# A change to a kernel

A Trainium2 kernel in raw Bass. Each change is traced through the code before it is run; then its result is given, and at the end why.

## The inputs

From the reference program:

~~~python
D_MODEL = 1024
BATCH = 1
SEQ = 128
DEPTH = 2
DEC_BATCH = 1
DEC_SEQ = 256
PAST_LEN = 128
GRID_W = 64
D_CONV = 512
CONV_K = 31
N_HEADS = 8
QK_NOPE = 64
QK_ROPE = 32
QK_DIM = QK_NOPE + QK_ROPE
V_DIM = 64
Q_LORA = 256
KV_LORA = 128
N_GROUPS = 4
EXPERTS_PER_GROUP = 4
N_EXPERTS = N_GROUPS * EXPERTS_PER_GROUP
TOP_K_IN_GROUP = 2
D_EXPERT = 256
ROPE_BASE = 10000.0
Q_BLOCK = 128
EPS = 1e-6
IN_W = 2 * D_CONV + Q_LORA + KV_LORA + QK_ROPE + 2 * D_MODEL
kernel_name = 'hybrid_conv_mla_hmoe_diffusion_step'
~~~

The reference program's inputs, by name, type and shape:

~~~text
x_prompt: float32 [1, 128, 1024]
x_sample: float32 [1, 256, 1024]
cache_ckv: float32 [1, 2, 128, 128]
cache_krope: float32 [1, 2, 128, 32]
c: float32 [1, 1024]
c_ctx: float32 [1024]
w_ada: float32 [2, 1024, 6144]
b_ada: float32 [2, 6144]
norm1: float32 [2, 1024]
w_in: float32 [2, 1024, 3488]
q_lora_norm: float32 [2, 256]
w_uq: float32 [2, 256, 768]
kv_lora_norm: float32 [2, 128]
w_ukv: float32 [2, 128, 1024]
q_norm: float32 [2, 96]
k_norm: float32 [2, 96]
w_o: float32 [2, 512, 1024]
conv_dw: float32 [2, 31, 512]
conv_dw_b: float32 [2, 512]
conv_ln_g: float32 [2, 512]
conv_ln_b: float32 [2, 512]
w_pw2: float32 [2, 512, 1024]
w_out: float32 [2, 1024, 1024]
norm2: float32 [2, 1024]
w_group: float32 [2, 1024, 4]
b_group: float32 [2, 4]
w_expert: float32 [2, 1024, 16]
b_expert: float32 [2, 16]
w1: float32 [2, 16, 1024, 256]
w3: float32 [2, 16, 1024, 256]
w2: float32 [2, 16, 256, 1024]
~~~

## The kernel

This version passes the check below. Parts that the changes do not touch are left out, as marked.

~~~python
from contextlib import ExitStack
import numpy as np
import concourse.bass as bass
from concourse import mybir
F32 = mybir.dt.float32
I32 = mybir.dt.int32
F32R = mybir.dt.float32r
ALU = mybir.AluOpType
ACT = mybir.ActivationFunctionType
AX_X = mybir.AxisListType.X
P = 128
LAYERS = 2
D = 1024
KD = D // P
# ... lines 15 to 22 left out
TAPS = 31
HALF = TAPS // 2
H, NOPE, ROPE, VD = 8, 64, 32, 64
QK = NOPE + ROPE
NF = ROPE // 4
QL, KVL = 256, 128
LAT_W = QL + KVL + ROPE
SMALL = 296
GROUPS, EPG = 4, 4
EXPERTS = GROUPS * EPG
FE = 256
EPS = 1e-6
U_CTX = HALF
U_LAT = HALF + CTX + HALF
U_W = U_LAT + LAT + HALF
Z_W = U_W - 2 * HALF
Z_LAT = CTX + HALF
UNIT = 2048
SLOTS = 6
ADA_UNITS = 6 * D * KD // UNIT
# ... lines 43 to 49 stand in the diff
COND_AT = 32 - 2
# ... lines 51 to 57 stand in the diff
            out += [("first", b), ("first", FIRST_STEPS + b)]
            if b < 2:
                out.append(("lat", b))
        out.append(("glu", 0))
        for c in range(1, KC):
            out += [("glu", c), next(ada)]
        out += [("uq", 0), ("ukv", 0)]
    else:
        out = [next(ada) for _ in range(ADA_AHEAD)] + [("lat", 0), ("lat", 1), next(ada)]
        for c in range(KC):
            out += [("glu", c), next(ada)]
        out += [("uq", 0), ("ukv", 0)]
    for c in range(KD):
        out += [("gate", c)] + [next(ada) for _ in range(GATE_ADAS[l][c])]
    nxt = iter(range(ADA_FIRST))
    for name in ("wo", "pw2"):
        for c in range(2):
            out += [(name, c), ("next", next(nxt))]
# ... lines 76 to 83 stand in the diff
PRE_BASE = [sum(PRE_UNITS[:l]) for l in range(LAYERS + 1)]
PAIR = 2
PAIRS = GROUPS // PAIR
PAIR_EXPERTS = PAIR * EPG
PAIR_UNITS = 3 * PAIR_EXPERTS
SPLIT = [e for e in PRE[0] if e[0] in ("lat", "glu", "gate", "wo", "pw2", "wout")]
SPLIT_AT = {e: n for n, e in enumerate(SPLIT)}
PRE_SPLITS = len(SPLIT)
EARLY_SPLITS = SPLIT_AT[("wo", 0)]
MOE_PLACES = 4
def place_of(n):
    if SPLIT_AT[("gate", 0)] <= n < EARLY_SPLITS:
        return (n - SPLIT_AT[("gate", 0)]) % 2
    return (n - EARLY_SPLITS + 2) % 3 if n >= EARLY_SPLITS else n % 3
def pair_stream():
    out = [("up", 0, 0), ("up", 0, 1)]
    for e in range(PAIR_EXPERTS - 1):
        out += [("up", e + 1, 0), ("up", e + 1, 1), ("down", e, 0)]
    return out + [("down", PAIR_EXPERTS - 1, 0)]
STREAM = pair_stream()
STREAM_AT = {e: n for n, e in enumerate(STREAM)}
_FIELDS = [("b_ada", 48), ("norm1", KD), ("norm2", KD), ("dw", KC * TAPS), ("dw_b", KC), ("ln_g", KC),
# ... lines 106 to 125 left out
def pair_steps(last):
# ... lines 127 to 138 left out
    return [(kind, n) for kind, n in out
            if not last or kind not in ("gather", "weights") and not (kind == "split" and n >= PAIR_UNITS)]
def adas_after(l, kind, c):
    n = PRE_AT[l][(kind, c)] + 1
    out = []
    while n < PRE_UNITS[l] and PRE[l][n][0] in ("ada", "next"):
# ... lines 145 to 175 left out
def pre_jobs():
    jobs = []
    def add(name, index, taker, bank=None):
        if bank is None:
            bank = add.next
            add.next = (add.next + 1) % add.banks
        jobs.append((name, index, bank, taker))
    add.next, add.banks = 1, ADA_BANK
# ... lines 184 to 210 left out
    for kind, n in attention_steps():
        if kind == "scores":
            add("s", n, "act", SCORE_BANKS[n % 3])
        elif kind == "turn":
            add("pT", n, "act" if n % 2 else "dve", TURN_BANKS[n % 3])
        elif kind == "weigh" and n % TT == TT - 1:
            add("oT", n // TT, "dve", 5 + n // TT % 2)
    add.next, add.banks = 0, ADA_BANK
# ... lines 219 to 221 left out
    for c in range(KD):
        add("pw2", c, "dve")
    for c in range(KD):
        if c == KD - 1:
            add("lrow", 0, "act", 2)
        add("wout", c, "dve", c % 2)
        if 2 <= c < HROW_EARLY + 2:
            add("hrow", c - 2, "dve", 5 + c % 2)
    add("ss", 1, "act", 3)
    add("lg", 0, "dve", 4)
    for c in range(HROW_EARLY, KD):
        add("hrow", c, "dve", 5 + c % 2 if c < KD - 1 else 0)
    add("rank", 0, "dve", 3)
    return jobs
JOBS = pre_jobs()
JOB = {(n, i): k for k, (n, i, _, _) in enumerate(JOBS)}
FULL_JOBS = [j for j in JOBS if j[0] != "o"]
FULL = {(n, i): k for k, (n, i, _, _) in enumerate(FULL_JOBS)}
TAKEN = {}
# ... lines 241 to 249 stand in the diff
    with ctx:
        def sem(name):
            return ctx.enter_context(nc.semaphore(name))
        def up32(n):
            return (n + 31) // 32 * 32
        where = [up32(nc.sbuf_base)]
        names = set()
        def place(name, n, dt=F32, at=None):
            assert name not in names
            names.add(name)
            if at is None:
                at = region(n)
            return nc.alloc_sbuf_tensor_at(name, [P, n], dt, offset=at)[:, :]
        def region(n):
            at = where[0]
            where[0] = up32(at + 4 * n)
            return at
        def v3(a, c):
            return a.rearrange("p (c n) -> p c n", c=c)
        ring = place("ring", SLOTS * UNIT)
# ... lines 270 to 274 left out
        ada_rows_at = region(ADA_COLS)
        ada_rows = place("ada_rows", ADA_COLS, at=ada_rows_at)
        places_sum = place("places_sum", PAIR * P, F32R, at=ada_rows_at)
        assert PAIR * P <= ADA_COLS
        mod = v3(place("mod", 48 * 2), 48)
# ... lines 280 to 285 left out
        assert TT * P + TT * 5 <= Z_W
# ... lines 287 to 291 left out
        counts = place("counts", 2 * LAYERS + 1, I32)
        rounds, before = counts[0:1, 0:LAYERS], counts[0:1, LAYERS:2 * LAYERS + 1]
# ... lines 294 to 306 left out
        assert CONV_PARTS * TOK + QUADS * Z_W <= CONV_DIAG * TOK and TAPS * QUAD <= 3 * TOK
        conv_at = region(KC * (U_W + Z_W) + 16)
        hrow_lo = v3(place("hrow_lo", TT * D, F32R, at=conv_at), TT)
        srow = v3(place("srow", 2 * P, F32R, at=conv_at + 4 * TT * D), 2)
        assert TT * D + 2 * P <= KC * (U_W + Z_W) + 16
# ... lines 312 to 320 left out
        o_at = q_at + 4 * UNIT
        assert o_at + 4 * UNIT <= k_at + 4 * KT * H * QK
        places_at = region(4 * UNIT)
        qT = v3(place("qT", H * TOK, at=places_at), H)
        kT = v3(place("kT", H * KEYS, at=places_at + 4 * H * TOK), H)
        w_hi = [place(f"w_hi{n}", UNIT, F32R, at=places_at + 4 * 2 * UNIT * n) for n in range(2)]
        w_lo = [place(f"w_lo{n}", UNIT, F32R, at=places_at + 4 * (2 * n + 1) * UNIT) for n in range(2)]
        w_hi.append(place("w_hi2", UNIT, F32R, at=o_at))
        w_lo.append(place("w_lo2", UNIT, F32R, at=q_at))
        w_hi.append(place("w_hi3", UNIT, F32R, at=v_at))
        w_lo.append(place("w_lo3", UNIT, F32R, at=h_hi_at + 4 * KD * TOK))
        work_at = region(3 * TOK + 2 * TOK + KEYS + 1024)
        hrow_hi = v3(place("hrow_hi", TT * D, F32R, at=work_at), TT)
        shift_flat = place("shift_parts", KD * SHIFT_ROWS, F32R, at=work_at + 4 * TT * D)
# ... lines 335 to 350 left out
        assert 2 * KD * PAIR * P <= KD * TOK + UNIT
        hs = v3(place("hs", 2 * FE, at=gates_at + 4 * (KD * TOK + UNIT)), 2)
        hm = v3(place("hm", 2 * FE, at=gates_at + 4 * (KD * TOK + UNIT + 2 * FE)), 2)
        moe_at = h_hi_at
        y_hi = [place("y_hi0", D, F32R, at=gates_at + 4 * 2 * KD * PAIR * P), place("y_hi1", D, F32R, at=moe_at)]
        y_lo = [place("y_lo0", D, F32R, at=q_at + 4 * 2 * UNIT), place("y_lo1", D, F32R, at=moe_at + 4 * D)]
        assert 2 * KD * PAIR * P + D <= KD * TOK + UNIT and 2 * UNIT + D + FE <= (TT + KT) * H * QK
        hT_hi = place("hT_hi", 2 * FE, F32R, at=moe_at + 4 * 2 * D).rearrange("p (s c n) -> p s c n", s=2, c=2)
        hT_lo = [v3(place("hT_lo0", FE, F32R, at=q_at + 4 * (2 * UNIT + D)), 2),
                 v3(place("hT_lo1", FE, F32R, at=moe_at + 4 * (KD * TOK + UNIT + TT * PAIR * P)), 2)]
        pickT = [place("pickT0", TOK, F32R, at=moe_at + 4 * (2 * D + 2 * FE)),
                 place("pickT1", TOK, F32R, at=work_at + 4 * TT * D)]
        assert 2 * D + 2 * FE + TOK <= KD * TOK and TT * D + TOK <= 3 * TOK + 2 * TOK + KEYS + 1024
        pick = v3(place("pick", TT * PAIR * P, F32R, at=moe_at + 4 * (KD * TOK + UNIT)), TT)
        assert UNIT + TT * PAIR * P + FE <= KD * TOK
        unused = place("unused", TT * LAT_W + ROPE, at=q_at + 4 * 2 * UNIT)
        assert 2 * UNIT + TT * LAT_W + ROPE <= (TT + KT) * H * QK
        assert where[0] <= nc.sbuf_usable_end
# ... lines 369 to 400 left out
        assert at[0] <= SMALL
# ... lines 402 to 412 left out
        assert rt_at[0] <= KT * ROPE
# ... lines 414 to 421 left out
        def pf(name):
            a, b = FIELD[name]
            return par[:, a:b]
        route_w = pf("route_w").rearrange("p (c n) -> p c n", c=KD)
        dw = pf("dw").rearrange("p (c n) -> p c n", c=KC)
        def slot(s, n=1):
            return ring[:, s * UNIT:(s + n) * UNIT]
# ... lines 429 to 431 left out
        par_loaded = sem("par_loaded")
# ... lines 433 to 440 left out
        adaT_full = sem("adaT_full")
        adaT_taken = sem("adaT_taken")
# ... lines 443 to 491 left out
        routed = sem("routed")
# ... lines 493 to 522 left out
        def rounds_before(eng, l):
# ... lines 524 to 526 left out
            return eng.value_load(before[0:1, l:l + 1], min_val=0, max_val=3 * PAIRS * LAYERS)
# ... lines 528 to 562 left out
        def _(sp):
# ... lines 564 to 567 left out
            for l in range(LAYERS):
# ... lines 569 to 603 left out
            total = rounds_before(sp, LAYERS)
# ... lines 605 to 608 left out
            sp.wait_ge(ckv_stored, 32 * LAYERS)
        @block.gpsimd
        def _(pool):
            pool.dma_start(par, par_in[0]).then_inc(par_loaded, 16)
            for l in range(LAYERS):
                pool.wait_ge(sq_ready, l * 2 * KD + KD)
                settle(pool)
                nc.gpsimd.memset(u[:, :, :], 0.0).then_inc(u_cleared, 1)
                pool.wait_ge(par_loaded, l * 16 + 16)
                pool.wait_ge(loaded, 32)
                nc.gpsimd.tensor_tensor(conv_diag, fold.unsqueeze(1).broadcast_to([P, TAPS, QUAD]),
                                        dw[:, 0, :].unsqueeze(2).broadcast_to([P, TAPS, QUAD]), ALU.mult
                                        ).then_inc(taps_spread, 1)
                wait_taken(pool, l, "latT", 2)
                pool.dma_start(ckv_out[l], ckvT[:, 0:CTX]).then_inc(ckv_stored, 16)
                pool.dma_start(kr_out[l], kr[:, 0, :]).then_inc(ckv_stored, 16)
                for i in range(SCORES):
                    n = CTX if score_of(i)[1] == 0 else LAT + PAST
                    pool.wait_ge(sums_inverted, l * SCORES + (i + 1))
                    nc.gpsimd.tensor_scalar(probs[i % PROBS][:, 0:n], probs[i % PROBS][:, 0:n], row_sum[:, i:i + 1], None,
# ... lines 629 to 634 stand in the diff
            mm = nc.tensor.matmul
            held = []
            def first(ins):
                if held:
                    ins.then_inc(held.pop(0), 1)
                return ins
            def transposes(out, srcs):
                for n, src in enumerate(srcs):
                    m = nc.tensor.transpose(out[:, n * P:(n + 1) * P], src, ident)
                    if n == 0 and len(srcs) > 1:
                        first(m)
                return m
            def product(out, lhs, rhs):
                n = len(lhs)
                for i in range(n):
                    m = mm(out, lhs[i], rhs[i], start=(i == 0), stop=(i == n - 1))
                    if i == 0 and n > 1:
                        first(m)
                return m
            def split_product(out, lhs, rhs, start=True, stop=True, await_chunk=None):
                n = len(lhs)
                for i, ((lh, ll), (rh, rl)) in enumerate(zip(lhs, rhs)):
                    if await_chunk is not None:
                        await_chunk(i)
                    for j, (a, b) in enumerate(((lh, rh), (lh, rl), (ll, rh))):
                        m = mm(out, a, b, start=(start and i == 0 and j == 0), stop=(stop and i == n - 1 and j == 2))
                        if i == 0 and j == 0:
                            first(m)
                return m
            def ada_rows_of(w, u, units):
                w = v3(w, KD)
                at = COND_AT - 2 * u
                for c in range(2):
                    for j in range(4):
                        m = mm(ps[32 * j:32 * j + 32, ADA_BANK, 0:ADA_COLS], condp[:, 2 * j + c, at:at + 32], w[:, 2 * j + c, :],
                               start=(u == 0 and c == 0), stop=(u == units - 1 and c == 1))
                        if c == 0 and j == 0:
                            first(m)
                return m
            def ada_columns(batches):
                pe.wait_ge(ada_taken, batches)
                for c in range(2):
                    m = mm(ps[:, ADA_BANK, c * 32:(c + 1) * 32], ada_rows[:, c * P:(c + 1) * P], fold, start=True, stop=True)
                    if c == 0:
                        first(m)
                m.then_inc(adaT_full, 1)
            pe.wait_ge(loaded, 32)
            pe.wait_ge(condp_ready, 1)
            for l in range(LAYERS):
# ... lines 684 to 694 left out
                def raw_unit(kind, c):
                    at = PRE_AT[l][(kind, c)]
                    pe.wait_ge(w_landed[pre_slot(l, at)], base16 + turns_in(l, at))
                    return slot(pre_slot(l, at))
                def split_unit(kind, c, chunks, width=None):
                    n = SPLIT_AT[(kind, c)]
                    wait_made(pe, base, n)
                    used = chunks * width if width else UNIT
                    hi, lo = (v3(a[place_of(n)][:, 0:used], chunks) for a in (w_hi, w_lo))
                    return lambda a, b: [(hi[:, d, a:b], lo[:, d, a:b]) for d in range(chunks)]
                def pairs(hi, lo, chunks, a, b):
                    return [(hi[:, d, a:b], lo[:, d, a:b]) for d in range(chunks)]
                def first_rows(b, k):
                    if k == 0:
                        pe.wait_ge(adaT_taken, b)
                    m = ada_rows_of(raw_unit("first", k * FIRST_STEPS + b), k, 2)
                    if k == 1:
                        m.then_inc(ada_full, 1)
                    held.append(raw_used)
                def ada(entry):
                    kind, n = entry
                    first_unit, end = ADA_PARTS[kind]
# ... lines 717 to 723 stand in the diff
                    m = ada_rows_of(w, n - first_unit, end - first_unit)
                    if n == end - 1:
                        m.then_inc(ada_full, 1)
                    held.append(raw_used)
                def square_sum():
                    out = begin("ss", 0)
                    for c in range(KD):
                        pe.wait_ge(sq_ready, l * 2 * KD + (c + 1))
                        for j in range(QUADS):
                            m = mm(out[QUAD * j:QUAD * (j + 1), 0:QTOK], ones[:, 0:QUAD],
                                   h[:, c, j * QTOK:(j + 1) * QTOK], start=(c == 0), stop=(c == KD - 1))
                            if c + j == 0:
                                first(m)
                    m.then_inc(psum_full, 1)
                def spread_root():
                    out = begin("spread")
                    pe.wait_ge(root_spread, l + 1)
                    for j in range(QUADS):
                        row = ident[:, QUAD * j:QUAD * j + 1].broadcast_to([P, P])
# ... lines 743 to 760 left out
                if l == 0:
# ... lines 762 to 765 left out
                    ada_columns(1)
                    outs = [begin("lat", t) for t in range(TT)]
                    for b in range(1, FIRST_STEPS):
                        first_rows(b, 0)
                        first_rows(b, 1)
                        ada_columns(b + 1)
# ... lines 772 to 775 left out
                else:
                    square_sum()
                    ada(PRE[l][0])
                    spread_root()
                    for e in PRE[l][1:ADA_AHEAD]:
                        ada(e)
                    outs = [begin("lat", t) for t in range(TT)]
                    for c in range(KD):
                        latent(c, outs)
                        if c == LAT_ADA:
                            for e in adas_after(l, "lat", 1):
                                ada(e)
                tokens = pairs(h_hi, h_lo, KD, 0, TOK)
                for c in range(KC):
# ... lines 790 to 794 left out
                    for e in adas_after(l, "glu", c):
                        ada(e)
# ... lines 797 to 832 left out
                for c in range(KD):
# ... lines 834 to 838 left out
                    for e in adas_after(l, "gate", c):
                        ada(e)
# ... lines 841 to 844 left out
                for n, (name, tiles) in enumerate((("qT", TT), ("kT", KT))):
# ... lines 846 to 850 left out
                    if n == 0:
# ... lines 852 to 855 left out
                        ada_columns(batches_before(l, "ada") + 1)
# ... lines 857 to 862 left out
                def turn_probs(i):
                    hd, t = score_of(i)
                    out = begin("pT", i)
                    if TURN_BANKS[i % 3] == ADA_BANK and i < 3:
                        pe.wait_ge(adaT_taken, batches_before(l, "ada") + 1)
# ... lines 868 to 892 left out
                for kind, n in attention_steps():
                    {"scores": scores, "turn": turn_probs, "weigh": weigh, "wo": wo_ahead}[kind](n)
# ... lines 895 to 902 left out
                for e in adas_after(l, "wo", 0):
                    ada(e)
                def widen(name, n, rhs, await_first=None):
                    w = split_unit(name, n, len(rhs))
                    for c in range(4):
                        out = begin(name, n * 4 + c)
                        if c == 0 and await_first is not None:
# ... lines 910 to 912 left out
                    for e in adas_after(l, name, n):
                        ada(e)
# ... lines 915 to 931 left out
                def behind_wout(c):
# ... lines 933 to 938 left out
                    if c == 6:
# ... lines 940 to 942 left out
                        if l < LAYERS - 1:
                            ada_columns(batches_before(l, "next") + 1)
# ... lines 945 to 950 left out
                    out = begin("lg")
                    wait_taken(pe, l, "lrow")
                    for t in range(TT):
                        mm(out[:, t * NR:(t + 1) * NR], lrow[:, t * P:(t + 1) * P], fold[:, 0:NR],
                           start=(t == 0), stop=False)
                    for st in range(2):
                        n = (TT + st) * NR
                        mm(out[:, n:n + NR], lrow[:, TOK + st:TOK + st + 1].broadcast_to([P, P]), fold[:, 0:NR],
                           start=False, stop=False)
                tokens = pairs(h_hi, h_lo, KD, 0, TOK)
                for c in range(KD):
                    n, half = divmod(c, 2)
                    if half == 0:
                        w = split_unit("wout", n, KD)
                    out = begin("wout", c)
                    split_product(out[:, 0:TOK], w(half * P, (half + 1) * P), tokens,
                                  await_chunk={0: sum_merged, KD - 1: last_row}.get(c)).then_inc(psum_full, 1)
                    if half == 1:
                        held.append(split_used)
# ... lines 970 to 975 stand in the diff
                for t in range(TT):
                    first(mm(out[:, t:t + 1], rs[:, t * P:(t + 1) * P], ones[:, 0:1], start=(t == 0), stop=False))
                pe.wait_ge(sq_ready, l * 2 * KD + 2 * KD)
                for t in range(TT):
                    m = mm(out[:, t:t + 1], h[:, KD - 1, t * P:(t + 1) * P], ones[:, 0:1], start=False, stop=(t == TT - 1))
                m.then_inc(psum_full, 1)
                out = ps_of("lg")
                pe.wait_ge(xa_ready, l * KD + KD)
                for t in range(TT):
                    m = mm(out[:, t * NR:(t + 1) * NR], xa[:, KD - 1, t * P:(t + 1) * P], route_w[:, KD - 1, :],
                           start=False, stop=(t == TT - 1))
# ... lines 987 to 992 stand in the diff
                for t in range(TT):
                    n = TT - t
# ... lines 995 to 1007 stand in the diff
                    for b in range(PAIR):
                        m = product(ps[:, 7, FE + b * n:FE + (b + 1) * n], [pick[:, t, b * P:(b + 1) * P].bitcast(F32) for t in range(TT)],
                                    [cwr[:, t, :] for t in range(TT)])
                    m.then_inc(cwg_full, 1)
                def place_sums(i):
                    pe.wait_ge(pick_ready, i * PAIR + (l + 1) * PAIR)
                    for t in range(TT):
                        m = mm(ps[:, 3, 0:PAIR * P], rms_rows[:, t, :], pick[:, t, :], start=(t == 0), stop=(t == TT - 1))
                        if t == 0:
                            first(m)
                    m.then_inc(ind_full, 1)
                def gather(i, quarter):
                    if quarter >= 2:
                        pe.wait_ge(hg_dve, i * QUARTERS + (quarter - 1))
                    for c in range(2):
                        out = ps[:, 4 + quarter % 2, c * PAIR * P:(c + 1) * PAIR * P]
                        f = 2 * quarter + c
                        for t in range(TT):
                            for part, src in enumerate((hrow_hi, hrow_lo)):
# ... lines 1027 to 1035 left out
                def pair_round(i, leads, last):
                    mbase = pe.snap(splits_before(pe, l, i) + PRE_SPLITS)
                    nxt = pe.snap(i + 1)
# ... lines 1039 to 1081 left out
                    def back(c, b):
# ... lines 1083 to 1085 left out
                        first(mm(out, y_hi[b][:, c * P:(c + 1) * P], pickT[b], start=(b == 0), stop=False))
# ... lines 1087 to 1094 left out
                    for e in range(PAIR_EXPERTS):
# ... lines 1096 to 1104 left out
                        elif not last:
                            pe.wait_ge(pickT_taken, i * PAIR + PAIR)
                            place_sums(nxt)
                            gather(nxt, 0)
                            gather(nxt, 1)
                        down(e)
                    if not last:
                        gather(nxt, 2)
                        gather(nxt, 3)
                        gather_weights(nxt)
# ... lines 1115 to 1119 left out
                    for c in range(BACK_EARLY, KD):
                        bank = BACK_BANKS[c]
                        if not last and bank in (7, 4, 5):
                            if bank == 7:
                                pe.wait_ge(cwg_taken, nxt + 1)
                            else:
                                pe.wait_ge(hg_dve, nxt * QUARTERS + (bank - 1))
# ... lines 1127 to 1130 left out
                    assert not held
# ... lines 1132 to 1140 left out
        def _(act):
# ... lines 1142 to 1154 left out
            for l in range(LAYERS):
# ... lines 1156 to 1162 left out
                def norm():
# ... lines 1164 to 1170 left out
                    af(rs[:, 0:QTOK], ps_of("ss", 0)[:, 0:QTOK], ACT.Sqrt, bias=eps[:, 0:1],
                       scale=1.0 / D).then_inc(taken["act"], 1)
                    hi(1 if l > 0 else 0)
                    for c in range(KD):
                        if l > 0 and c == 0 or l == 0 and c % 2 == 0:
                            act.wait_ge(layer_set, c // 2 + 1 if l == 0 else FIRST_STEPS + l)
                        act.wait_ge(xn_ready, l * KD + (c + 1))
                        for st, (a, b) in enumerate(((0, CTX), (CTX, TOK))):
                            m = af(h_hi[:, c, a:b], h[:, c, a:b], ACT.Identity, bias=mod[:, c, st:st + 1], scale=1.0)
# ... lines 1180 to 1190 left out
                chain(af(unused[:, TT * LAT_W:TT * LAT_W + ROPE], pf("cache_kr"), ACT.Square, accum_out=kr_ss[:, TT:TT + 1]))
# ... lines 1192 to 1228 left out
                af(z[:, 0, :], ps_of("csum")[:, 0:Z_W], ACT.Identity, bias=pf("dw_b")[:, 0:1]).then_inc(taken["act"], 1)
# ... lines 1230 to 1279 left out
                for c in range(KC):
                    m = af(z[:, c, :], z[:, c, :], ACT.Silu, scale=pf("ln_g")[:, c:c + 1], bias=pf("ln_b")[:, c:c + 1])
# ... lines 1282 to 1313 left out
                af(rms, ps_of("ss", 1)[:, 0:TT], ACT.Sqrt, bias=eps[:, 0:1], scale=1.0 / D).then_inc(taken["act"], 1)
# ... lines 1315 to 1335 left out
                def pair_round(i, last):
                    hi = make_hi_of(i)
                    nxt = act.snap(i + 1)
# ... lines 1339 to 1359 left out
                    for kind, n in pair_steps(last):
                        if kind == "gather":
                            if n == 0:
                                sums_placed(nxt)
                            gathered(nxt, n)
                        elif kind != "weights":
                            {"split": hi, "places": places, "gate": silu, "turn": hT, "sum": total}[kind](n)
# ... lines 1367 to 1382 left out
        def _(dve):
# ... lines 1384 to 1408 left out
            def ada_copy(batches):
                dve.wait_ge(ada_full, batches)
                copy(ada_rows, ps[:, ADA_BANK, 0:ADA_COLS]).then_inc(ada_taken, 1)
            def ada_finish(batches, out, bias, units):
                dve.wait_ge(adaT_full, batches)
                src = ps[:, ADA_BANK, 0:64].rearrange("p (c u s) -> p c u s", c=2, s=2)[:, :, 0:units, :]
                vt(out.rearrange("p (u c) s -> p c u s", c=2), src,
                   bias.rearrange("p (u c) -> p c u", c=2).unsqueeze(3).broadcast_to([P, 2, units, 2]), ALU.add
                   ).then_inc(adaT_taken, 1)
            def first_finish(b):
                dve.wait_ge(adaT_full, b + 1)
                src = ps[:, ADA_BANK, 0:64].rearrange("p (c u s) -> p c u s", c=2, s=2)[:, :, 0:2, :]
                out = mod[:, 0:2 * ADA_FIRST, :].rearrange("p (k b c) s -> p b c k s", k=2, c=2)[:, b]
                bias = const[:, C_ADA:C_ADA + 2 * ADA_FIRST].rearrange("p (k b c) -> p b c k", k=2, c=2)[:, b]
                vt(out, src, bias.unsqueeze(3).broadcast_to([P, 2, 2, 2]), ALU.add).then_inc(adaT_taken, 1)
            dve.sem_inc(split_lo, 1)
            dve.sem_inc(x_moe, KD)
            for l in range(LAYERS):
# ... lines 1427 to 1436 left out
                def gain(which, name, a=0, b=KD):
                    return stt(amp[:, which, a:b, :], mod[:, 24 * which + 8 + a:24 * which + 8 + b, :], 1.0,
                               pf(name)[:, a:b].unsqueeze(2).broadcast_to([P, b - a, 2]), ALU.add, ALU.mult)
                def first_gain(b):
                    ada_copy(b + 1)
                    first_finish(b)
                    dve.wait_ge(adaT_taken, b + 1)
# ... lines 1444 to 1457 left out
                else:
                    dve.wait_ge(adaT_taken, batches_before(l, "ada"))
# ... lines 1460 to 1483 left out
                if l > 0:
                    dve.wait_ge(layer_set, FIRST_STEPS + l)
                def below(c):
                    dve.wait_ge(h_hi_done, l * KD + (c + 1))
                    for st, (a, b) in enumerate(((0, CTX), (CTX, TOK))):
                        m = stt(h_lo[:, c, a:b], h[:, c, a:b], mod[:, c, st:st + 1],
# ... lines 1490 to 1504 left out
                mark(copy(kr[:, TT, :], pf("cache_kr")))
# ... lines 1506 to 1509 left out
                def conv_taps(chunks, n):
                    for _ in range(n):
# ... lines 1512 to 1516 left out
                        if tap == 0:
                            wait_taken(dve, l, "glu_a", c)
                            m = vs(z[:, c, :], src, dw[:, c, 0:1], pf("dw_b")[:, c:c + 1], ALU.mult, ALU.add)
# ... lines 1520 to 1528 left out
                for c in range(KC):
# ... lines 1530 to 1535 left out
                    if c == LATT_AFTER:
                        mark(copy(ckvT[:, TOK:KEYS], pf("cache_ckv")))
                        for n in range(3):
                            wait_full(dve, l, "latT", n)
                            part = pf("q_lora")[:, n:n + 1] if n < 2 else pf("kv_lora")
# ... lines 1541 to 1583 left out
                def gain_queries():
                    dve.wait_ge(dve_order, count[0])
                    for t in range(TT):
                        mark(vt(q[:, t, :, :], q[:, t, :, :], bc_row(pf("q_norm"), H), ALU.mult))
# ... lines 1588 to 1597 left out
                def gain_keys():
                    dve.wait_ge(dve_order, count[0])
                    for t in range(KT):
                        mark(vt(k[:, t, :, :], k[:, t, :, :], bc_row(pf("k_norm"), H), ALU.mult))
                steps = [None, divide_queries, gain_queries, lambda: rotate_rows(q), divide_keys, gain_keys,
                         lambda: rotate_rows(k), None]
                for c in range(KD):
                    if steps[c] is not None:
                        steps[c]()
                    conv_taps(KC, CONV_GATES[c])
                    if 8 + c < EARLY_SPLITS:
                        lo(8 + c)
                ada_copy(batches_before(l, "ada") + 1)
                assert sum(taps_done) == KC * TAPS
                wait_full(dve, l, "mean")
                for c in range(KC):
                    m = stt(z[:, c, :], ps_of("mean")[:, 0:Z_W], -1.0 / DC, z[:, c, :], ALU.mult, ALU.add)
                m.then_inc(taken["dve"], 1)
                wait_taken(dve, l, "var")
                chain(nc.vector.reciprocal(rs[:, :], rs[:, :]))
                wait_taken(dve, l, "mean")
# ... lines 1619 to 1626 stand in the diff
                    n = CTX if score_of(i)[1] == 0 else LAT + PAST
                    wait_full(dve, l, "s", i)
                    nc.vector.tensor_reduce(row_max[:, i:i + 1], ps_of("s", i)[:, 0:n], AX_X, ALU.max, negate=True
                                            ).then_inc(max_ready, 1)
                def copy_pT(i):
                    n = CTX if score_of(i)[1] == 0 else LAT + PAST
                    wait_full(dve, l, "pT", i)
                    if i >= TURNED:
                        wait_weighed(dve, l, (i - TURNED) // 2)
                    copy(probsT[:, i % TURNED, 0:n], ps_of("pT", i)[:, 0:n]).then_inc(taken["dve"], 1)
                def invert(i):
                    wait_taken(dve, l, "s", i)
                    nc.vector.reciprocal(row_sum[:, i:i + 1], row_sum[:, i:i + 1]).then_inc(sums_inverted, 1)
                def oT_rest(p):
                    dve.wait_ge(oT_hi_done, l * 4 + (p + 1))
                    lower(oT_lo[:, p, :], ps_of("oT", p)[:, 0:TOK], oT_hi[:, p, :]).then_inc(taken["dve"], 1)
                def lo_half(half):
                    n = EARLY_SPLITS
                    a, b = half * (UNIT // 2), (half + 1) * (UNIT // 2)
# ... lines 1646 to 1670 left out
                shift2 = mod[:, 3 * KD:4 * KD, :]
# ... lines 1672 to 1676 left out
                splits = iter(range(EARLY_SPLITS + 3, PRE_SPLITS))
                for c in range(KD):
# ... lines 1679 to 1681 left out
                    if c % 4 == 3:
                        lo(next(splits))
# ... lines 1684 to 1686 left out
                for c in range(KD):
# ... lines 1688 to 1693 left out
                    if c % 4 == 3:
                        if c == KD - 1:
                            finish_sum(c)
                        lo(next(splits))
# ... lines 1698 to 1703 left out
                for c in range(KD):
                    if l < LAYERS - 1 and c == KD - 2:
                        ada_copy(batches_before(l, "next") + 1)
                    if l < LAYERS - 1 and c == KD - 1:
                        ada_finish(batches_before(l, "next") + 1, mod[:, 0:2 * ADA_FIRST, :],
                                   pf("b_ada")[:, 2 * (ADA_UNITS - ADA_FIRST):2 * ADA_UNITS], ADA_FIRST)
# ... lines 1710 to 1714 left out
                    for st, (a, b) in enumerate(((0, CTX), (CTX, TOK))):
                        m = stt(x[:, c, a:b], ps_of("wout", c)[:, a:b], mod[:, 16 + c, st:st + 1], x[:, c, a:b],
# ... lines 1717 to 1748 left out
                chain(vt(lshift, src[:, TT:TT + 2, :], pf("route_b").unsqueeze(1).broadcast_to([P, 2, NR]), ALU.add))
                for t in range(TT):
                    m = stt(lg[:, t, :], src[:, t, :], inv[:, t:t + 1], lshift[:, min(t, 1), :], ALU.mult, ALU.add)
                m.then_inc(taken["dve"], 1)
                wait_taken(dve, l, "lg")
                g_lg = lg[:, :, 0:GROUPS]
                chain(nc.vector.tensor_reduce(best, g_lg, AX_X, ALU.max))
                one_hot(oh_r[:, 0:TT, :], g_lg, best).then_inc(onehot_ready, 1)
                for c in range(HROW_EARLY, KD):
                    rows_rest(c)
                dve.wait_ge(onehot_ready, l + 1)
                wait_full(dve, l, "rank")
                rank = ps_of("rank")[:, 0:(TT + 1) * 4].rearrange("p (t n) -> p t n", n=4)
                mark(vt(tie, rank[:, 0:TT, :], oh_g, ALU.mult))
                nc.vector.tensor_reduce(most[:, 0:1], rank[:, TT, :], AX_X, ALU.max).then_inc(taken["dve"], 1)
                dve.wait_ge(dve_order, count[0])
                mark(nc.vector.tensor_reduce(pos, tie, AX_X, ALU.add))
                wait_taken(dve, l, "rank")
                chain(vs(most[:, 1:2], most[:, 0:1], float(P), 1.0, ALU.is_gt, ALU.add))
                chain(stt(most[:, 2:3], most[:, 0:1], float(2 * P), most[:, 1:2], ALU.is_gt, ALU.add))
# ... lines 1769 to 1783 stand in the diff
                    for t in range(TT):
                        own = tmp16[:, t * 16:(t + 1) * 16].rearrange("p (e g) -> p e g", e=EPG)
                        mark(vt(own, lg[:, t, GROUPS:NR].rearrange("p (g e) -> p e g", g=GROUPS),
                                oh_g[:, t, :].unsqueeze(1).broadcast_to([P, EPG, GROUPS]), ALU.mult))
                    dve.wait_ge(dve_order, count[0])
                    chain(nc.vector.tensor_reduce(e_own.rearrange("p t e -> p (t e)"),
                                                  tmp16.rearrange("p (n g) -> p n g", g=GROUPS), AX_X, ALU.add))
                    chain(nc.vector.tensor_reduce(m1, e_own, AX_X, ALU.max))
                    chain(one_hot(oh_1, e_own, m1))
                    chain(stt(e_rest, oh_1, -3.0e38, e_own, ALU.mult, ALU.add))
                    chain(nc.vector.tensor_reduce(m2, e_rest, AX_X, ALU.max))
                    vt(ex[:, :, 4], m2, m1, ALU.subtract).then_inc(ex_in, PAIRS)
                def weigh_experts(i0):
                    chain(one_hot(oh_2, e_rest, m2))
                    dve.wait_ge(ex_out, dve.snap(i0 + PAIRS))
                    mark(nc.vector.tensor_reduce(gw, exo[:, :, 0:4], AX_X, ALU.add))
                    chain(vs(dn, exo[:, :, 4], 1.0, None, ALU.add))
                    chain(vt(dn, dn, gw, ALU.mult))
                    chain(nc.vector.reciprocal(v1, dn))
# ... lines 1803 to 1820 left out
                def pair_round(i, pair, last):
                    lo = make_lo_of(i)
                    nxt = dve.snap(i + 1)
# ... lines 1824 to 1836 left out
                    def places(_):
# ... lines 1838 to 1840 left out
                        make_pick(0 if last else (pair + 1) * PAIR)
# ... lines 1842 to 1848 left out
                    for kind, n in pair_steps(last):
                        if kind == "gather":
                            gathered(nxt, n)
                        elif kind == "weights":
                            weighed(nxt)
                        else:
                            {"split": lo, "places": places, "gate": gated, "turn": hT, "sum": total}[kind](n)
                    for c, bank in enumerate(BACK_BANKS):
                        dve.wait_ge(back_full, i * KD + (c + 1))
                        for st, (a, b) in enumerate(((0, CTX), (CTX, TOK))):
                            m = stt(x[:, c, a:b], ps[:, bank, a:b], mod[:, 40 + c, st:st + 1], x[:, c, a:b],
# ... lines 1860 to 1872 left out
                    weigh_experts(i0)
                    lo(2)
                    weighed(i0)
                    for pair in range(PAIRS):
                        pair_round(dve.snap(i0 + pair) if pair else i0, pair, pair == PAIRS - 1)
def _fold(w, cols):
    kk, n = w.shape
    return w.reshape(kk // P, P, n // cols, cols).transpose(2, 1, 0, 3).reshape(n // cols, P, kk // P * cols)
def _unit(a):
    out = np.zeros((P, UNIT), np.float32)
    out[:, :a.shape[1]] = a
    return out[None]
def _pre_units(w, l):
    w_in = w["w_in"][l]
    i0, i3 = 2 * DC, 2 * DC + LAT_W
    glu = w_in[:, :i0].reshape(D, 2, KC, P).transpose(0, 2, 1, 3).reshape(D, i0)
    latent = _fold(w_in[:, i0:i3], LAT_W).reshape(P, 2, 4 * LAT_W)
    ukv = w["w_ukv"][l].reshape(KVL, H, NOPE + VD)
    ukv = np.concatenate([ukv[:, :, :NOPE].reshape(KVL, -1), ukv[:, :, NOPE:].reshape(KVL, -1)], axis=1)
# ... lines 1892 to 1898 stand in the diff
    up = w13.reshape(EXPERTS, 2, 4, P, 2 * FE).transpose(0, 1, 3, 2, 4).reshape(EXPERTS, 2, P, UNIT)
    down = w["w2"][l].reshape(EXPERTS, 2, P, D).transpose(0, 2, 1, 3).reshape(EXPERTS, P, UNIT)
    return np.stack([np.stack([up[pair * PAIR_EXPERTS + e, half] if kind == "up" else down[pair * PAIR_EXPERTS + e]
                               for kind, e, half in STREAM]) for pair in range(PAIRS)])
def _columns(a):
    return a.reshape(-1, P).T
def _params(w, l):
    row = lambda a: np.broadcast_to(a.reshape(1, -1), (P, a.size))
    route = np.concatenate([w["w_group"][l], w["w_expert"][l]], axis=1)
    parts = {
        "b_ada": np.concatenate([_columns(w["b_ada"][l])[:, 16:], _columns(w["b_ada"][(l + 1) % LAYERS])[:, :16]], axis=1),
        "norm1": _columns(w["norm1"][l]), "norm2": _columns(w["norm2"][l]),
        "dw": w["conv_dw"][l].reshape(TAPS, KC, P).transpose(2, 1, 0).reshape(P, -1),
        "dw_b": _columns(w["conv_dw_b"][l]), "ln_g": _columns(w["conv_ln_g"][l]), "ln_b": _columns(w["conv_ln_b"][l]),
        "q_lora": _columns(w["q_lora_norm"][l]), "kv_lora": _columns(w["kv_lora_norm"][l]),
        "q_norm": row(w["q_norm"][l]), "k_norm": row(w["k_norm"][l]),
        "route_b": row(np.concatenate([w["b_group"][l], w["b_expert"][l]])),
        "route_w": route.reshape(KD, P, NR).transpose(1, 0, 2).reshape(P, -1),
        "cache_ckv": w["cache_ckv"][0, l].T, "cache_kr": w["cache_krope"][0, l],
# ... lines 1918 to 1933 left out
def kernel(**inputs):
# ... lines 1935 to 1938 left out
    arrays = {
        "wpre": np.concatenate([_pre_units(w, l) for l in range(LAYERS)]),
        "wmoe": np.stack([_moe_units(w, l) for l in range(LAYERS)]),
        "x0": np.ascontiguousarray(tokens.reshape(TOK, KD, P).transpose(2, 1, 0)),
        "cond": np.ascontiguousarray(np.stack([_columns(w["c_ctx"]), _columns(w["c"][0])], axis=2)),
        "par_in": np.stack([_params(w, l) for l in range(LAYERS)]),
        "const_in": np.concatenate([_constants(), _columns(w["b_ada"][0])[:, :16]], axis=1),
    }
    nc = bacc.Bacc("TRN2", target_bir_lowering=False, num_devices=1)
    args = [nc.dram_tensor(n, a.shape, F32, kind="ExternalInput").ap() for n, a in arrays.items()]
    outs = [("x_out", (P, KD, TOK)), ("ckv_out", (LAYERS, P, CTX)), ("kr_out", (LAYERS, CTX, ROPE))]
    args += [nc.dram_tensor(n, s, F32, kind="ExternalOutput").ap() for n, s in outs]
    build(nc, *args)
    r = run_bass_kernel_spmd(nc, [arrays], core_ids=[0]).results[0]
    y = r["x_out"].transpose(2, 1, 0).reshape(TOK, D)
    return (y[None, :CTX], y[None, CTX:], r["ckv_out"].transpose(0, 2, 1)[None], r["kr_out"][None])
~~~

## The check

Each version is built for the chip and then run in the instruction-level simulator with its race detector on. The run must end, and the outputs must be finite and agree with the reference within bounds. A version can fail by a data race, a semaphore race, a deadlock, NaN or inf, wrong values, a read of memory that it has not written, or a refusal by the build. The simulator fills memory that was never written with NaN and refuses most reads of bytes that still belong to an earlier tile.

## Change 1, to the kernel above

~~~diff
--- before.py
+++ after.py
@@ -43,7 +43,8 @@
 ADA_FIRST = 2 * D * KD // UNIT
 ADA_COLS = UNIT // KD
 FIRST_STEPS = ADA_FIRST // 2
-GATE_ADAS = [(1, 2, 2, 2, 2, 2, 1, 1), (1,) * KD]
+GATE_ADAS = [(1, 1, 1, 1, 1, 1, 1, 2), (0, 1, 0, 1, 0, 1, 0, 1)]
+ADA_LATE = 5 * D * KD // UNIT
 ADA_AHEAD = 3
 ADA_BANK = 7
 QTOK = TOK // 4
@@ -51,7 +52,7 @@
 LAT_ADA = 3
 NEXT_WOUT = (1, 1, 2, 0)
 def pre_stream(l):
-    ada = iter([("ada", n) for n in range(ADA_FIRST, ADA_UNITS)])
+    ada = iter([("ada", n) for n in range(ADA_FIRST, ADA_LATE)])
     if l == 0:
         out = []
         for b in range(FIRST_STEPS):
@@ -76,8 +77,8 @@
     for c in range(4):
         out.append(("wout", c))
         out += [("next", next(nxt)) for _ in range(NEXT_WOUT[c])]
-    assert not list(nxt)
-    return out
+    assert not list(nxt) and not list(ada)
+    return out + [("late", n) for n in range(ADA_LATE, ADA_UNITS)]
 PRE = [[e for e in pre_stream(l) if l < LAYERS - 1 or e[0] != "next"] for l in range(LAYERS)]
 PRE_AT = [{e: n for n, e in enumerate(units)} for units in PRE]
 PRE_UNITS = [len(units) for units in PRE]
@@ -241,9 +242,9 @@
 for _who in ("act", "dve"):
     for _k, (_n, _i, _, _) in enumerate([j for j in JOBS if j[3] == _who]):
         TAKEN[(_n, _i)] = (_who, _k)
-ADA_PARTS = {"ada": (ADA_FIRST, ADA_UNITS), "next": (0, ADA_FIRST)}
+ADA_PARTS = {"ada": (ADA_FIRST, ADA_LATE), "late": (ADA_LATE, ADA_UNITS), "next": (0, ADA_FIRST)}
 def batches_before(l, kind):
-    return FIRST_STEPS + 2 * l + (0 if kind == "ada" else 1)
+    return FIRST_STEPS + 3 * l + {"ada": 0, "next": 1, "late": 2 if l < LAYERS - 1 else 1}[kind]
 N_TAKEN = {who: sum(j[3] == who for j in JOBS) for who in ("act", "dve")}
 def build(nc, wpre, wmoe, x0, cond, par_in, const_in, x_out, ckv_out, kr_out):
     ctx = ExitStack()
@@ -629,6 +630,7 @@
                                             ALU.mult).then_inc(probs_scaled, 1)
                 if l < LAYERS - 1:
                     pool.wait_ge(routed, l + 1)
+                    pool.wait_ge(adaT_taken, batches_before(l, "late") + 1)
                     pool.dma_start(par, par_in[l + 1]).then_inc(par_loaded, 16)
         @block.tensor
         def _(pe):
@@ -717,7 +719,7 @@
                     w = raw_unit(kind, n)
                     if n == first_unit:
                         pe.wait_ge(adaT_taken, batches_before(l, kind))
-                        if kind == "next":
+                        if kind != "ada":
                             wait_taken(pe, l, "pT", max(i for i in range(SCORES) if TURN_BANKS[i % 3] == ADA_BANK))
                         else:
                             pe.wait_ge(x_moe, done * KD + (BACK_BANKS.index(ADA_BANK) + 1))
@@ -970,6 +972,8 @@
                         for e in adas_after(l, "wout", n):
                             ada(e)
                     behind_wout(c)
+                rest = [("late", n) for n in range(ADA_LATE, ADA_UNITS)]
+                ada(rest[0])
                 fold_rows()
                 out = begin("ss", 1)
                 pe.wait_ge(sums_ready, l + 1)
@@ -987,6 +991,7 @@
                 m.then_inc(psum_full, 1)
                 for c in range(HROW_EARLY, KD):
                     turn_rows(c)
+                ada(rest[1])
                 out = begin("rank")
                 pe.wait_ge(onehot_ready, l + 1)
                 mm(out[:, 0:(TT + 1) * GROUPS], counting[:, P:2 * P], oh_r, start=True, stop=False)
@@ -995,13 +1000,15 @@
                     m = mm(out[:, (t + 1) * GROUPS:(TT + 1) * GROUPS], counting[:, 0:P],
                            oh_r[:, t:t + 1, :].broadcast_to([P, n, GROUPS]), start=False, stop=(t == TT - 1))
                 m.then_inc(psum_full, 1)
+                for e in rest[2:]:
+                    ada(e)
+                ada_columns(batches_before(l, "late") + 1)
                 assert not held
                 pe.wait_ge(routed, l + 1)
                 n = passes(pe, l)
                 wait_taken(pe, l, "rank")
                 wait_taken(pe, l, "srow")
-                if l < LAYERS - 1:
-                    pe.wait_ge(adaT_taken, batches_before(l, "next") + 1)
+                pe.wait_ge(adaT_taken, batches_before(l, "late") + 1)
                 settle(pe)
                 def gather_weights(i):
                     n = EPG + 1
@@ -1619,8 +1626,8 @@
                 for c in range(KC):
                     m = vt(z[:, c, :], z[:, c, :], rs[:, :], ALU.mult)
                 m.then_inc(z_normed, 1)
-                ada_finish(batches_before(l, "ada") + 1, mod[:, 2 * ADA_FIRST:2 * ADA_UNITS, :],
-                           pf("b_ada")[:, 0:2 * (ADA_UNITS - ADA_FIRST)], ADA_UNITS - ADA_FIRST)
+                ada_finish(batches_before(l, "ada") + 1, mod[:, 2 * ADA_FIRST:2 * ADA_LATE, :],
+                           pf("b_ada")[:, 0:2 * (ADA_LATE - ADA_FIRST)], ADA_LATE - ADA_FIRST)
                 dve.wait_ge(adaT_taken, batches_before(l, "ada") + 1)
                 gain(1, "norm2").then_inc(gain2_ready, 1)
                 def peak(i):
@@ -1769,15 +1776,19 @@
                 mark(copy(rounds[0:1, l:l + 1], most[0:1, 2:3]))
                 chain(stt(low[0:1, 0:1], most[0:1, 2:3], float(PAIRS), prev[0:1, :], ALU.mult, ALU.add))
                 copy(before[0:1, l + 1:l + 2], low[0:1, 0:1]).then_inc(routed, 1)
-                def make_pick(g):
+                def make_pick(g, between=None):
                     for b in range(PAIR):
+                        if b == 1 and between is not None:
+                            between()
                         for t in range(TT):
                             m = vs(pick[:, t, b * P:(b + 1) * P], slot_no, pos[:, t:t + 1], oh_g[:, t, g + b:g + b + 1],
                                    ALU.is_equal, ALU.mult)
                         m.then_inc(pick_ready, 1)
-                make_pick(0)
+                make_pick(0, lambda: ada_copy(batches_before(l, "late") + 1))
                 dve.wait_ge(routed, l + 1)
                 n = passes(dve, l)
+                ada_finish(batches_before(l, "late") + 1, mod[:, 2 * ADA_LATE:2 * ADA_UNITS, :],
+                           pf("b_ada")[:, 2 * (ADA_LATE - ADA_FIRST):2 * (ADA_UNITS - ADA_FIRST)], ADA_UNITS - ADA_LATE)
                 rewind()
                 def choose(i0):
                     mark(vt(ex[:, :, 0:4], g_lg, b4(best), ALU.subtract))
@@ -1892,7 +1903,8 @@
     by = {"lat": np.concatenate([_unit(latent[:, n]) for n in range(2)]), "glu": _fold(glu, 256),
           "gate": _fold(w_in[:, i3:], 256), "uq": _unit(_fold(w["w_uq"][l], H * QK)[0]), "ukv": _unit(ukv),
           "pw2": _fold(w["w_pw2"][l], 512), "wo": _fold(w["w_o"][l], 512), "wout": _fold(w["w_out"][l], 256),
-          "ada": _fold(w["w_ada"][l], ADA_COLS), "first": _fold(w["w_ada"][l], ADA_COLS), "next": _fold(w["w_ada"][(l + 1) % LAYERS], ADA_COLS)}
+          "ada": _fold(w["w_ada"][l], ADA_COLS), "first": _fold(w["w_ada"][l], ADA_COLS),
+          "late": _fold(w["w_ada"][l], ADA_COLS), "next": _fold(w["w_ada"][(l + 1) % LAYERS], ADA_COLS)}
     return np.stack([by[kind][n] for kind, n in PRE[l]])
 def _moe_units(w, l):
     w13 = np.concatenate([w["w1"][l], w["w3"][l]], axis=2)
~~~

### Trace

1. Hunks in order.
   - `GATE_ADAS`, `ADA_LATE`: fewer modulation units in the gate stage, and a new split constant.
   - `pre_stream`: "ada" stops at `ADA_LATE`; "late" units are appended after the last "wout".
   - `ADA_PARTS`, `batches_before`: a third batch kind; counts of `ada_full`, `ada_taken`, `adaT_full`, `adaT_taken` shift.
   - Pool: one more wait before `par` is reloaded.
   - `ada`: "late" takes the "next" branch of bank guards (PSUM bank 7).
   - PE tail: `ada(rest[0])` before `fold_rows()`, `ada(rest[1])` after the row turns, the rest and `ada_columns` after "rank"; the `adaT_taken` wait becomes unconditional.
   - DVE: the early `ada_finish` shrinks to `mod` 16:40; a late `ada_copy` goes between the two picks; a late `ada_finish` writes `mod` 40:48.
   - `_pre_units`: a "late" array.

2. Constants. `ADA_UNITS` = 6·1024·8/2048 = 24, `ADA_FIRST` = 8, `ADA_LATE` = 20, `ADA_COLS` = 256, `FIRST_STEPS` = 4. "ada" is now 8..19, twelve units. `KC` is 512/128 = 4.
   Layer 0 takes 3 in the glu loop and 1·7+2 = 9 in the gates: 12. Layer 1 takes 3 + 1 + 4 = 8 ahead, and the gates add 4: 12. The iterator never runs dry and `assert not list(nxt) and not list(ada)` holds; "next" takes 4 + (1+1+2+0) = 8. Four late units replace four ada units, so each `PRE_UNITS[l]`, and hence the starting slot of the expert stream, is unchanged.

3. Is each unit consumed in stream order, and only once? The tail of layer 0 is `wout2, next, next, wout3, late20..23`; layer 1's is `wout0..3, late20..23`. `adas_after(l, "wout", 3)` loops while the kind is in `("ada", "next")`, so it stops at late20 and emits nothing. `rest` then emits 20, 21, 22, 23 in order. The last ada unit, 19, follows gate 7 in both layers (tuples end in 2 and 1), ahead of `ada_columns(batches_before(l, "ada") + 1)`. Host data: `by["late"]` folds `w_ada[l]` into 24 units, so indices 20..23 exist and belong to the right layer.

4. Batch numbers. Layer 0: first 1..4, ada 4→5, next 4+0+1=5→6, late 6→7. Layer 1: ada 4+3=7→8, late 4+3+1=8→9. No gap and no repeat. keep Layer 1's DVE wait `adaT_taken >= batches_before(1,"ada")` = 7 includes the late batch, which DVE has itself finished by then.

5. Bank 7. What else could be in it when late20 starts? In layer 0 late20 waits `adaT_taken >= 6`, so the "next" columns have been read; it also waits for the last `pT` on bank 7. In layer 1 it waits 8 and the same `pT`. The printed jobs after attention use banks 0/1 (wout), 2, 3, 4, 5, 6 and 0; `add.banks` = 7 keeps the rotation to 0..6. The accumulation stays open across ss, lg, hrow and rank matmuls, but those start in other banks. The PSUM page of the Trainium skill says a starting matmul clears bits only in its own bank and the quadrants it writes, so bits in bank 7 survive.
   Within the batch, `start=(u == 0 and c == 0)` fires once for each j, each on its own quadrant 32j. u runs 0..3 and `at` is 30, 28, 26, 24, inside the range already used by sixteen units.

6. Afterwards: `ada_columns(7)` waits `ada_taken >= 7`, so DVE has read the rows before columns overwrite 0:64. The next writer of bank 7 is `gather_weights` at `ps[:, 7, FE + ...]`, and the experts' back products come later. The now unconditional `pe.wait_ge(adaT_taken, batches_before(l, "late") + 1)` stands before them, in layer 1 too. That closes the collision with the DVE read.

7. `ada_rows` shares bytes with `places_sum`. Could the late copy overwrite live sums, or the reverse? The copy waits on `ada_full` 7, which follows the previous `ada_columns` reads on PE, whose matmuls complete in order. `places_sum` gets new contents only after `ind_full`, a later PE matmul of `place_sums`, issued after late `ada_columns`. For layer 1, its "ada" copy already follows layer 0's rounds. No overlap.

8. Is `condp` still intact this late? Its placement is left out, but layer 1's ada units read it after layer 0's whole expert stage, with `condp_ready` awaited once; so nothing in that stage may replace it. `fold` is likewise read in layer 1.

9. Deadlock question at `ada(rest[0])`. PE waits `adaT_taken` 6; DVE gives it at the start of c == 7 of the wout loop, needing `adaT_full` 6 from `behind_wout(6)`, already issued, and wout 0..6, also issued. PE is past wout 7 then. No cycle.
   At the pick: DVE waits `ada_full` 7 between b = 0 and b = 1. PE reaches unit 23 after rank, which needs `onehot_ready`, incremented before. PE does not wait on `pick_ready` before `ada_columns`. Then PE needs `ada_taken`, given; DVE's finish needs `adaT_full`, given; `routed` was incremented before the picks. Open.
   Slots: late23 reuses the slot of the unit six earlier (a "next" in layer 0, wout1 in layer 1), both consumed earlier on PE. The release code on the sync queue is left out; the printed tail of layer 0 already mixed raw and split kinds.

10. `held`. After wout 7 it may hold `split_used`; `ada(rest[0])` pops it at its first matmul and appends `raw_used`. `fold_rows` pops nothing as printed; the ss loop's `first` pops at t = 0. After `ada(rest[1])` the rank matmuls do not pop, but `ada(rest[2])` does, `ada(rest[3])` pops the next, and `ada_columns` pops the last at c == 0. `assert not held` passes. Each release rides on a later matmul, so the unit's reads are over.

11. Values. Early finish: 12 units into `mod[:, 16:40]` with bias 0:24; src has (c u s) = 2·16·2 and takes 0:12. Late: 4 units into 40:48 with bias 2·12..2·16 = 24:32, matching `_columns(b_ada[l])[:, 16:]`, where entry 24 is column 40. Readers between the two finishes: norm2 gain uses 32:40, `shift2` 24:32, the wout gate 16:24. Only the back products read `mod[:, 40 + c, ...]`.

12. Is the late write ordered with that read on DVE? The Vector page warns that queue order alone does not make a read after write safe. Here DVE increments `adaT_taken`, PE waits on it before the gathers, and DVE reads only after `back_full` from PE. Ordered through the semaphores. Layer 1's overwrite comes after layer 0's reads on the same engine, with many waits between.

13. Bias and `par`. The late finish reads `pf("b_ada")` after `routed`, so the old reload condition alone would race. `pool.wait_ge(adaT_taken, batches_before(l, "late") + 1)` = 7 sits before the DMA, and DVE needs nothing from that DMA to get there. Closed.

14. Weighing: every printed place closes. The riskiest new access is the late bias read of `par` against its reload, closed by the Pool wait; next is bank 7 handed to `gather_weights`, closed by the unconditional PE wait. What remains is the unprinted slot release and `rewind()`. The forecast is a pass.

Verdict before the run: it passes the check (chance of passing: 86 in 100).

### Result

The version passed the check. It also gave the right result on a Trainium2 chip.

## Why change 1 passed

A near version failed with a data race:

~~~text
RaceCondition: Single-core race (core 0)
READ(par_51) without proper synchronization with prior op WRITE(par_51) that updates par_loaded to 32, but this READ only waited on par_loaded >= 16. The prior op is SDMA packets on SWDGE queue 0 (qPoolDynamic) engines 0,1,2,3,4,5,6,7,8,9,10,11,12,13,14,15 (#3 on engine 0).
Prior Instruction I-1216 :  PL DMACopy wait:S[routed]>=1 out=[dt.float32@par_51_set:[[735, 128], [1, 735]]] in=[dt.float32@par_in_set+94080:[[735, 128], [1, 735]]] queue=qPoolDynamic mode=Copy oob_is_err=True cce_op=AluOpType.bypass single_packet=False ant_dge_precooked=False  update:S[par_loaded]+=16
[cut]
~~~

From that version to this one:

~~~diff
--- before.py
+++ after.py
@@ -631,4 +631,5 @@
                 if l < LAYERS - 1:
                     pool.wait_ge(routed, l + 1)
+                    pool.wait_ge(adaT_taken, batches_before(l, "late") + 1)
                     pool.dma_start(par, par_in[l + 1]).then_inc(par_loaded, 16)
         @block.tensor
~~~

The easiest place to break was the reuse of `par`. The change moves the last read of layer 0's `b_ada` past the old reload signal. On DVE, `copy(before[0:1, l + 1:l + 2], low[0:1, 0:1]).then_inc(routed, 1)` comes first. The late `ada_finish` then reads `pf("b_ada")[:, 2 * (ADA_LATE - ADA_FIRST):2 * (ADA_UNITS - ADA_FIRST)]`, columns 24 to 31.

Pool reloads the same buffer with `par_in[l + 1]`. With only `pool.wait_ge(routed, l + 1)`, that DMA may land while the late read is pending. The near version's message shows this: the write is the DMA with `wait:S[routed]>=1` that takes `par_loaded` to 32, and the reader had waited only on 16. It does not name the reading instruction; the late `ada_finish` is the likely one.

The one added line, `pool.wait_ge(adaT_taken, batches_before(l, "late") + 1)`, waits for 7 in layer 0. `ada_finish` gives that count by `.then_inc(adaT_taken, 1)` on the very instruction that reads the bias, so the reload starts after the read completes. DVE needs nothing from this reload to reach it, so no cycle forms.

In the kernel before the change, the printed `par` reads of layer 0, the last being `route_b`, precede `routed`, so that wait sufficed. The rule comes from the message and the code.

The trace in hindsight. The forecast was right. Step 13 decided it: it found the late bias read after `routed` and closed it with the Pool wait at 7, the line the near version lacked.

Step 9 is false in "both consumed earlier on PE": for wout1, PE reads the `w_hi`/`w_lo` copies through `split_unit`, not the ring slot. Step 10's "`fold_rows` pops nothing as printed" rests on the block that opens with `out = begin("lg")`, whose matmuls are not wrapped in `first`; the `def` line above it and the body of `begin` are left out, so the name is inferred. Step 8 inferred `condp` from layer 1's use, and step 9 left the slot release unprinted. The pass settles in the simulator that slot release, `rewind()` and the `held` order work for this build; the chip run gave the right result too.

To carry over. When a read of a reloaded buffer is moved past the semaphore that permits the reload, check that the reload also waits on an increment that shows the moved read complete, such as one carried by the moved read itself.
